# A change to a kernel

A Trainium2 kernel in raw Bass. Each change is traced through the code before it is run; then its result is given, and at the end why.

## The inputs

From the reference program:

~~~python
D_MODEL = 2048
BATCH = 1
SEQ = 1024
DEPTH = 1
D_MIX = D_MODEL
D_CONV = D_MIX // 2
CONV_GROUPS = 8
CONV_WIDTH = 31
D_SSD = D_MIX - D_CONV
SSD_HEAD_DIM = 64
SSD_HEADS = D_SSD // SSD_HEAD_DIM
SSD_GROUPS = 2
SSD_STATE = 128
SSD_CONV_WIDTH = 4
SSD_CHUNK = 128
SSD_XBC = D_SSD + 2 * SSD_GROUPS * SSD_STATE
D_IN_TOTAL = 2 * D_CONV + D_SSD + SSD_XBC + SSD_HEADS
N_EXPERTS = 32
N_EXPERT_GROUPS = 8
EXPERTS_PER_GROUP = N_EXPERTS // N_EXPERT_GROUPS
TOP_K = 2
D_EXPERT = 512
MOE_BLOCK = 128
EPS = 1e-6
kernel_name = "hymba_conformer_ssd_grouped_moe_adaln"
_drawn_inputs = setup_inputs
def setup_inputs(seed: int = 0) -> dict:
    key = jax.random.key(seed)
    ks = jax.random.split(key, 26)
    f32 = jnp.float32
    n = lambda k, s, sc: jax.random.normal(k, s, f32) * sc
    gn = SSD_GROUPS * SSD_STATE
    dt0 = jnp.exp(jax.random.uniform(ks[13], (DEPTH, SSD_HEADS), f32)
                  * (np.log(0.1) - np.log(1e-3)) + np.log(1e-3))
    return {
        "x": n(ks[0], (BATCH, SEQ, D_MODEL), 1.0),
        "c": n(ks[1], (BATCH, D_MODEL), 1.0),
        "w_mod": n(ks[2], (DEPTH, D_MODEL, 6 * D_MODEL), 0.5 * D_MODEL ** -0.5),
        "b_mod": n(ks[3], (DEPTH, 6 * D_MODEL), 0.02),
        "norm1_w": 1.0 + n(ks[4], (DEPTH, D_MODEL), 0.02),
        "w_in": n(ks[5], (DEPTH, D_MODEL, D_IN_TOTAL), D_MODEL ** -0.5),
        "conv_dw_w": n(ks[6], (DEPTH, CONV_WIDTH, D_CONV), CONV_WIDTH ** -0.5),
        "conv_dw_b": n(ks[7], (DEPTH, D_CONV), 0.02),
        "conv_ln_w": 1.0 + n(ks[8], (DEPTH, D_CONV), 0.02),
        "conv_ln_b": n(ks[9], (DEPTH, D_CONV), 0.02),
        "ssd_conv_w": n(ks[10], (DEPTH, SSD_CONV_WIDTH, SSD_XBC), SSD_CONV_WIDTH ** -0.5),
        "ssd_conv_b": n(ks[11], (DEPTH, SSD_XBC), 0.02),
        "a_log": jnp.log(jax.random.uniform(ks[12], (DEPTH, SSD_HEADS), f32, 1.0, 16.0)),
        "dt_bias": dt0 + jnp.log(-jnp.expm1(-dt0)),
        "d_skip": 1.0 + n(ks[14], (DEPTH, SSD_HEADS), 0.02),
        "ssd_norm_w": 1.0 + n(ks[15], (DEPTH, D_SSD), 0.02),
        "w_out": n(ks[16], (DEPTH, D_MIX, D_MODEL), D_MIX ** -0.5),
        "norm2_w": 1.0 + n(ks[17], (DEPTH, D_MODEL), 0.02),
        "w_router": n(ks[18], (D_MODEL, N_EXPERTS), D_MODEL ** -0.5),
        "router_bias": n(ks[19], (N_EXPERTS,), 0.01),
        "w_gate": n(ks[20], (DEPTH, N_EXPERTS, D_MODEL, D_EXPERT), D_MODEL ** -0.5),
        "w_up": n(ks[21], (DEPTH, N_EXPERTS, D_MODEL, D_EXPERT), D_MODEL ** -0.5),
        "w_down": n(ks[22], (DEPTH, N_EXPERTS, D_EXPERT, D_MODEL), D_EXPERT ** -0.5),
        "final_norm_w": 1.0 + n(ks[23], (D_MODEL,), 0.02),
    }
def setup_inputs(seed=0):
    import zlib
    import numpy as np
    out = dict(_drawn_inputs(seed))
    spreads = {}
    factors = {'norm1_w': 3.723,
     'conv_dw_b': 13.842,
     'conv_ln_w': 21.635,
     'conv_ln_b': 23.286,
     'ssd_conv_b': 10.229,
     'd_skip': 51.264,
     'ssd_norm_w': 18.681,
     'final_norm_w': 8.13,
     'norm2_w': 4.422}
    for name, (base, spread) in spreads.items():
        noise = np.random.default_rng([zlib.crc32(name.encode()), seed]).standard_normal(out[name].shape)
        drawn = base * np.exp(spread * noise) if base else spread * noise
        out[name] = __import__('jax').numpy.asarray(drawn.astype(out[name].dtype))
    for name, factor in factors.items():
        out[name] = (out[name] * factor).astype(out[name].dtype)
    return out
~~~

## The kernel

This version passes the check below. Parts that the changes do not touch are left out, as marked.

~~~python
from contextlib import ExitStack
import numpy as np
import concourse.bass as bass
from concourse import mybir
F32 = mybir.dt.float32
U32 = mybir.dt.uint32
I32 = mybir.dt.int32
F32R = mybir.dt.float32r
ALU = mybir.AluOpType
ACT = mybir.ActivationFunctionType
X = mybir.AxisListType.X
ds = bass.ds
P = 128
D = 2048
KT = D // P
SEQ = 1024
# ... lines 17 to 27 left out
E = 32
G = 8
FE = 512
FT = FE // P
BLK = 64
EG = E // G
PACK, SHIFT = 4, 6
MAX_ITEMS = 2 * SEQ // BLK + E - 1
# ... lines 36 to 41 left out
    def __init__(self, eng, sem, base=0):
        self.eng, self.sem, self.base, self.n = eng, sem, base, 0
# ... lines 44 to 47 left out
def hybrid_layer(nc, x, c, w_mod, b_mod, norm1_w, w_in, conv_dw_w, conv_dw_b, conv_ln_w, conv_ln_b,
# ... lines 49 to 52 left out
    w_gate, w_up, w_down = w_gate[0], w_up[0], w_down[0]
    def scratch(name, shape, dt=F32):
        return nc.dram_tensor(name, shape, dt, kind="Internal").ap()
# ... lines 56 to 67 left out
    def sem(name):
        assert name not in sems
        sems[name] = nc.alloc_semaphore(name=name)
        return sems[name]
# ... lines 72 to 81 left out
    with top:
        ps = top.enter_context(nc.psum_tensor("ps", [P, 8 * 512], F32))
        ident = sb(top, "ident", [P, P])
# ... lines 85 to 105 left out
        with ExitStack() as st:
# ... lines 107 to 190 left out
            PARTS = ((0, KT // 2), (KT // 2, 3 * KT // 4), (3 * KT // 4, KT))
# ... lines 192 to 207 left out
            ys_off = ys_at[0]
# ... lines 209 to 233 left out
            BANK_Y, BANK_O, BANK_X, BANK_C, BANK_T = 0, 1024, 2048, 3072, 3584
# ... lines 235 to 256 left out
            def ssd_sync(sp):
                def load(j):
                    cols = slice(j * P, (j + 1) * P)
                    if j >= 3:
                        sp.wait_ge(s_rel, 2 * j - 4)
                    sp.dma_start(csb[:, j % 3, :, :].rearrange("p h l -> p (h l)"),
                                 cst_d[H * j:H * j + H, :].rearrange("(a h) l -> a (h l)", a=1).broadcast_to((P, H * P))
                                 ).then_inc(s_csb[j % 3], 16)
                    if j >= 3:
                        sp.wait_ge(s_yo, j - 2)
                    if j > 0:
                        sp.dma_start(xc[:, j % 3, :, :], xbc_d[:, :, cols].rearrange("a p n -> p a n")).then_inc(s_ch[j % 3], 16)
                    if j >= 2:
                        sp.wait_ge(s_zt, j - 1)
                    sp.dma_start(zc[:, j % 2, :, :], zs_d[:, :, cols].rearrange("a p n -> p a n")).then_inc(s_zl[j % 2], 16)
# ... lines 272 to 374 left out
            def ssd_scalar(act):
                def copy_z(j):
# ... lines 377 to 379 left out
                    act.activation(zt[:, j % 2, :], ps[:, BANK_X:BANK_X + DS], ACT.Copy).then_inc(s_zc, 1)
# ... lines 381 to 435 left out
            def ssd_vector(dve):
# ... lines 437 to 447 left out
                def x_dt(j):
                    dve.wait_ge(s_xt, j + 1)
                    dve.wait_ge(s_xdd, j)
                    dve.tensor_tensor(xd[:], heads(ps[:, BANK_X:BANK_X + DS]), per_head(dtt, j), ALU.mult).then_inc(s_xd, 1)
# ... lines 452 to 457 left out
                for q in range(CT):
                    dve.tensor_scalar(diagd[:, q, :], ident[:], vecs[:, q, V_D:V_D + 1], None, ALU.mult).then_inc(s_dg, 1)
# ... lines 460 to 462 left out
                for j in range(TT):
# ... lines 464 to 471 left out
                    if j + 1 < TT:
                        dve.wait_ge(s_st, j + 1)
                        dve.wait_ge(s_b, j + 1)
                        dve.tensor_tensor(hst[:], hst[:], heads(ps[:, BANK_X:BANK_X + DS]), ALU.add).then_inc(s_hst, 1)
# ... lines 476 to 499 left out
            with nc.Block() as block:
                @block.sync
                def _(sp):
# ... lines 503 to 510 left out
                    for t in range(KT):
                        for v in range(2):
# ... lines 513 to 515 left out
                            sp.dma_start(dst, wm2_v[:, t, v * D:v * D + 1024]).then_inc(s_wm[m], 16)
                        if t in (KT // 2, KT // 2 + 2, KT // 2 + 4):
                            first((t - KT // 2) // 2)
                    for part in (1, 2):
                        for t in range(KT):
# ... lines 521 to 528 left out
                            c0 = PARTS[part][0] * P
# ... lines 530 to 537 left out
                    def load(r, q, col, it):
                        k = 2 * r + q
                        if not isinstance(col, int):
                            sp.lower_val(col * 4)
                        sp.wait_ge(s_wsp[k % 3], 2 * it + k // 3)
                        sp.dma_start(wraw_i[:, k % 3, :, :], wi_v[:, 8 * q:8 * q + 8, ds(col, P)]).then_inc(s_w[k % 3], 16)
# ... lines 544 to 552 left out
                def _(pool):
                    pool.memset(vrow[:], 0.0).then_inc(s_vz, 1)
                    pool.memset(ident[:], 0.0).then_inc(s_const, 1)
# ... lines 556 to 620 left out
                def first_proj(pe, r, part):
                    t0, t1 = PARTS[part]
                    pe.wait_ge(s_wsp[r], t0 // 8 + 1)
# ... lines 624 to 645 left out
                def _(pe):
# ... lines 647 to 667 left out
                    pe.transpose(ps[:, 2048:2048 + 3 * KT], mrow[:], ident[0:3 * KT, 0:3 * KT]).then_inc(s_vtr, 1)
                    def mod_columns(part):
                        t0, t1 = PARTS[part]
# ... lines 671 to 745 left out
                def act_z(act, it):
                    tile_done(act, 2, it)
                    act.wait_ge(s_u, it + 1)
                    act.activation(sg[:], ps[:, 2048:3072], ACT.Silu).then_inc(s_z, 1)
                    act.wait_ge(s_z, it + 1)
                    act.dma_start(zs_d[ds(it, 1), :, :].rearrange("a p n -> (a p) n"), sg[:]).then_inc(s_zs, 16)
# ... lines 752 to 755 left out
                def act_xbc(act, r, it):
# ... lines 757 to 759 left out
                    act.activation(sg[:], acc[:], ACT.Silu).then_inc(s_xo, 1)
# ... lines 761 to 763 left out
                def _(act):
                    act.dma_start(ccol[:], c.rearrange("a (p t) -> (a p) t", t=KT)).then_inc(s_cl, 16)
                    for n, src in enumerate((b_mod[0, 0:D], b_mod[0, D:2 * D], norm1_w[0])):
                        act.dma_start(mrow[n * KT:(n + 1) * KT, :], src.rearrange("(t p) -> t p", p=P)).then_inc(s_ml3, 16)
# ... lines 768 to 771 left out
                    for r, n, w, src in rows:
                        act.dma_start(vrow[r:r + n, 0:w], src).then_inc(s_vrow, 16)
                    act.dma_start(dsk[:], bcast(d_skip, H)).then_inc(s_vrow, 16)
                    act.wait_ge(s_cl, 16)
                    act.activation(cact[:], ccol[:], ACT.Silu).then_inc(s_cact, 1)
                    act.wait_ge(s_const, 10)
                    for g in range(2):
# ... lines 779 to 784 left out
                        act.activation(std[:, 4 * g:4 * g + 4], ssq[:, 4 * g:4 * g + 4], ACT.Sqrt, bias=epsc[:],
                                       scale=1.0 / D).then_inc(s_std, 1)
# ... lines 787 to 858 left out
                    for i in range(1, NB):
# ... lines 860 to 891 left out
                        else:
                            act.wait_ge(s_cb, XT)
                            act.activation(xc[:, 0, xbc_tile(XT - 1), :], acc[:, 0:P], ACT.Silu).then_inc(s_x6, 1)
# ... lines 895 to 987 left out
                def _(dve):
# ... lines 989 to 992 left out
                    def mod_piece(part, t):
                        for v in range(2):
                            src, m, turn = wm_piece(part, t, v)
# ... lines 996 to 1146 left out
        with ExitStack() as st:
# ... lines 1148 to 1172 left out
            HALF = 4 * KT
# ... lines 1174 to 1195 left out
            s_oa, s_of, s_res, s_sqp = (sem("out_tile_done"), sem("out_tile_scaled"), sem("residual_added"),
# ... lines 1197 to 1205 left out
            KORD = list(range(CT, 2 * CT)) + list(range(CT))
# ... lines 1207 to 1224 left out
                    return 4 * j + q
                return 4 * HT + (EARLIER.index((j - HT, q)) if q < 3 else len(EARLIER) + j - HT)
            def tbank(g):
# ... lines 1228 to 1237 stand in the diff
            h2_half = h2_d.rearrange("n (h c) -> (n h) c", h=2)
            def visit(o):
# ... lines 1240 to 1258 stand in the diff
                    at = place_at[0]
# ... lines 1260 to 1269 stand in the diff
            hot = place("hot", [P, 2 * TT, P], F32, 64 * KB)
            gp = place("gp", [P, D], F32, 72 * KB)
            hot2 = place("hot2", [P, 2 * TT, NI], F32, 80 * KB)
            val = place("val", [P, 2 * TT, 2, NI], F32, 85 * KB)
# ... lines 1274 to 1287 stand in the diff
            q1, q2, q3, q4, gs, keep = (t3(n, TT, G) for n in ("q1", "q2", "q3", "q4", "gs", "keep"))
            r1, r2 = t3("r1", TT), t3("r2", TT)
            f128, fid = t3("f128", P), t3("fid", TT, 2)
            wE, w8, thr = t3("wE", E), t3("w8", G), t3("thr", SEQ // BLK)
            pf, pside = t3("pf", 1), t3("pside", 1)
            i64, f64 = place("i64", [P, P], I32), t3("f64", P)
            tp = t3("tp", TT, E)
            cnt, nb, xinc, code = (t3(n, E) for n in ("cnt", "nb", "xinc", "code"))
            cmp16 = t3("cmp16", E, SEQ // BLK)
            first = t3("first", E)
            df = t3("df", TT, 2)
            ci = place("ci", [P, 2 * TT], I32)
            part_i = place("part_i", [P, 3, 2 * TT], I32)
# ... lines 1301 to 1314 stand in the diff
            s_guq = [sem(f"gate_up_quarter_done{q}") for q in range(4)]
            s_dt = [sem(f"down_part_done{t}") for t in range(FT)]
            s_xz, s_tix, s_oixc, s_xr2, s_xt2, s_xT = (
                sem("rows_zeroed"), sem("row_index_ready"), sem("out_index_ready"), sem("rows_loaded"),
                sem("rows_transposed"), sem("rows_evacuated"))
            s_gs, s_hb, s_hbt, s_hT, s_or, s_os = (
# ... lines 1321 to 1327 left out
            BANK_GU, BANK_D, BANK_X, BANK_H, BANK_G2 = 0, 512, 1536, 2560, 3072
            def last_item(eng):
                return eng.value_load(nitems_d[0:1, 0:1], min_val=E - 1, max_val=MAX_ITEMS - 1)
            def packed_word(eng, w):
                return eng.value_load(nitems_d[0:1, 2 + w:3 + w], min_val=0, max_val=(1 << SHIFT * PACK) - 1)
            def blocks_through(words, o):
                return (words[o // PACK] >> (SHIFT * (o % PACK))) & ((1 << SHIFT) - 1)
            with nc.Block() as block:
                def transposes(pe, j, q):
                    g = group(j, q)
                    pe.wait_ge(s_res, HT * (4 * (j // HT) + q) + j % HT + 1 if j >= HT else 3 * HT + j + 1)
                    if g >= 2:
                        pe.wait_ge(s_xe, g - 1)
                    for a in range(4):
                        last = pe.transpose(ps[:, tbank(g) + a * P:tbank(g) + (a + 1) * P],
                                            x1_tile(j)[:, (4 * q + a) * P:(4 * q + a + 1) * P], ident[:])
                    last.then_inc(s_xt, 1)
                def logits(pe, j, ts=range(KT), part=0):
                    pe.wait_ge(s_xe, group(j, ts[-1] // 4) + 1)
                    at = lcols(j, part)
                    for t in ts:
                        last = pe.matmul(ps[:, at:at + E], x1T_tile(j)[:, t * P:(t + 1) * P], wrs[:, t, :],
                                         start=(t == ts[0]), stop=(t == ts[-1]))
                    last.then_inc(s_lg, 1)
                def block_end(eng, b, j):
                    if j < HT - 1:
# ... lines 1354 to 1394 stand in the diff
                        n, k = (g // KT) % 4, KORD[g % KT]
                        if g >= 3:
                            sp.wait_ge(s_wos, g - 2)
                            sp.dma_start(wraw_o[:, g % 3, :], wo_v[:, k, n * 512:(n + 1) * 512]).then_inc(s_wo[g % 3], 16)
                        if g == 6:
                            sp.dma_start(g1row[:], bcast(b_mod[:, 2 * D:3 * D], D)).then_inc(s_g1b, 16)
                        if g == HALF - 6:
                            sp.wait_ge(s_rst, 64)
                            for v, src in enumerate((modr_d[0, :], modr_d[1, :], b_mod[0, 4 * D:5 * D], b_mod[0, 3 * D:4 * D],
                                                     norm2_w[0])):
                                sp.dma_start(mcol[v * KT:(v + 1) * KT, :], src.rearrange("(t p) -> t p", p=P)).then_inc(s_mcl, 16)
                            sp.dma_start(wr[:], w_router.rearrange("(t p) e -> p t e", p=P)).then_inc(s_wr, 16)
                        if g == HALF + 2:
                            sp.wait_ge(s_wou, HALF)
                            sp.dma_start(rows[:, 0, :], bcast(modr_d[0, :], D)).then_inc(s_ld[0], 16)
                        if g == HALF + 4:
                            sp.dma_start(h2a[:], bcast(b_mod[:, 4 * D:5 * D], D)).then_inc(s_ld[1], 16)
                        if g == HALF + 6:
                            sp.dma_start(x1T[:], bcast(norm2_w, D)).then_inc(s_ld[2], 16)
                        if g == HALF + 8:
                            sp.dma_start(rows[:, 1, :], bcast(modr_d[1, :], D)).then_inc(s_ld[3], 16)
                        if g == HALF + 12:
                            sp.wait_ge(s_scb, 2)
# ... lines 1418 to 1455 stand in the diff
                        sp.dma_start(x1_last(j), x1_d[j * P:(j + 1) * P, :]).then_inc(s_xf[j], 16)
                @block.gpsimd
                def _(pool):
                    def x_load(j):
                        pool.dma_start(x1_tile(j), x[j * P:(j + 1) * P, :]).then_inc(s_xr[j], 16)
                    def x1_store(j):
                        pool.wait_ge(s_res, 16 * (j // HT) + 12 + j % HT + 1)
# ... lines 1463 to 1467 left out
                    for r in range(2 * KT):
                        if r >= 2:
                            pool.wait_ge(s_gu, r - 1)
                        c0 = 5 * D + 1024 + r // KT * 512
                        pool.dma_start(gslot[:, r % 2, :], wm2_v[:, r % KT, c0:c0 + 512]).then_inc(s_gl[r % 2], 16)
# ... lines 1473 to 1495 left out
                    pool.wait_ge(s_res, 8 * HT)
                    pool.memset(xrow[:], 0.0).then_inc(s_xz, 1)
                    pool.wait_ge(s_gp, 32)
                    pool.dma_start(gp[0:1, :], b_mod[:, 5 * D:6 * D], accum_op=ALU.add).then_inc(s_gb, 16)
                    pool.wait_ge(s_its, 16)
                    def gather(i, col):
                        pool.tensor_copy(tix[:], col).then_inc(s_tix, 1)
                        pool.wait_ge(s_tix, i + 1)
                        pool.tensor_tensor(pace[:], ones[:, 0:1], ones[:, 0:1], ALU.mult)
                        pool.indirect_dma_start(out=xrow[:], out_offset=None, in_=h2_half,
# ... lines 1506 to 1512 stand in the diff
                        pool.indirect_dma_start(out=x1_half,
                                                out_offset=bass.IndirectOffsetOnAxis(ap=oixc[:], axis=0),
                                                in_=orow[:], in_offset=None,
                                                bounds_check=x_rows, oob_is_err=False, compute_op=ALU.add).then_inc(s_os, 16)
# ... lines 1517 to 1519 left out
                        pool.wait_ge(s_h2s[j], 16)
                    pool.wait_ge(s_gix, 1)
# ... lines 1522 to 1538 stand in the diff
                    for g in range(PIECES):
                        half, i, k, s = g // HALF, g % KT, KORD[g % KT], g % 3
                        pe.wait_ge(s_wos, g + 1)
# ... lines 1542 to 1544 left out
                        for j in range(HT):
                            if i == 0 and g > 0:
                                pe.wait_ge(s_of, HT * (g // KT - 1) + j + 1)
                            hi, lo = y[:, half, 0, j, k % CT, :], y[:, half, 1, j, k % CT, :]
# ... lines 1549 to 1566 left out
                        if g == HALF + 1:
                            pe.wait_ge(s_mcl, 80)
                            pe.wait_ge(s_rc, 4)
                            pe.transpose(ps[:, 3072:3072 + 5 * KT], mcol[0:5 * KT, :], ident[0:5 * KT, 0:5 * KT]).then_inc(s_mct, 1)
# ... lines 1571 to 1573 left out
                        for j in range(HT):
# ... lines 1575 to 1577 left out
                            elif g == xt_piece(j) + 4:
# ... lines 1579 to 1600 left out
                    pe.wait_ge(s_its, 16)
                    n_items = last_item(pe)
                    words = [packed_word(pe, 0)]
                    pe.wait_ge(s_gb, 16)
                    pe.wait_ge(s_gws, 1)
                    pe.wait_ge(s_ls, 2)
                    for n in range(2):
                        for half in range(2):
                            c0 = HALF_ROW * half + 512 * n
                            last = pe.matmul(ps[BLK * half:BLK * half + BLK, BANK_G2 + 512 * n:BANK_G2 + 512 * n + 512],
# ... lines 1611 to 1640 stand in the diff
                        act.dma_start(landing(t), ycv_d[t, :, :]).then_inc(s_yl[t], 16)
                    def round_y(t):
                        act.wait_ge(s_yl[t], 16)
# ... lines 1644 to 1647 left out
                    def squares(b, js=range(HT)):
                        for j in js:
                            jj = HT * (b // 4) + j
                            act.wait_ge(s_res, HT * b + j + 1)
# ... lines 1652 to 1655 left out
                    def std(half):
                        act.wait_ge(s_sq2, half + 1)
                        act.activation(std2[:, HT * half:HT * half + HT], ssq2[:, HT * half:HT * half + HT], ACT.Sqrt,
                                       bias=epsc[:], scale=1.0 / D).then_inc(s_std2, 1)
# ... lines 1660 to 1673 left out
                    def exp_logits(half):
                        act.wait_ge(s_ls, half + 1)
                        act.activation(rex[:, HT * half:HT * half + HT, :], lsum, ACT.Exp, scale=-1.0).then_inc(s_rex, 1)
# ... lines 1677 to 1726 left out
                    act.dma_start(nitems_d[:, :], nit[0:1, :]).then_inc(s_its, 16)
                    act.wait_ge(s_its, 16)
                    n_items = last_item(act)
                    act.wait_ge(s_g2, 1)
# ... lines 1731 to 1737 stand in the diff
                    for j in range(TT):
                        act.wait_ge(s_xf[j], 16)
                        if j >= 1:
# ... lines 1741 to 1743 left out
                        act.activation(rst3[:, j:j + 1], ssq3[:, j:j + 1], ACT.Sqrt, bias=epsc[:], scale=1.0 / D).then_inc(s_std3, 1)
# ... lines 1745 to 1752 left out
                def _(dve):
                    def scale_tile(b, j):
                        block_end(dve, b, j)
                        n = HT * b + j
                        if n >= 2:
                            dve.wait_ge(s_res, n - 1)
                        cols = slice(512 * (b % 4), 512 * (b % 4) + 512)
                        dve.tensor_tensor(tmp[:, j % 2, :], ps[:, 512 * j:512 * j + 512], g1row[:, cols], ALU.mult).then_inc(s_of, 1)
                    def add_tile(b, j):
                        jj = HT * (b // 4) + j
                        cols = slice(512 * (b % 4), 512 * (b % 4) + 512)
# ... lines 1764 to 1766 left out
                        dve.tensor_tensor(x1_tile(jj)[:, cols], x1_tile(jj)[:, cols], tmp[:, j % 2, :], ALU.add).then_inc(s_res, 1)
# ... lines 1768 to 1778 left out
                    def g2_row(r):
# ... lines 1780 to 1783 left out
                        src = gslot[:, r % 2, :]
                        if t == 0:
                            ins = dve.tensor_scalar(gacc[:], src, cact[:, 0:1], None, ALU.mult)
                        else:
                            dve.wait_ge(s_gu, r)
                            ins = dve.scalar_tensor_tensor(out=gacc[:], in0=src, scalar=cact[:, t:t + 1], in1=gacc[:],
# ... lines 1790 to 1810 left out
                    def bias_logits(half):
                        n = 2 * half
                        dve.wait_ge(s_lg, (HT, 3 * HT)[half])
# ... lines 1814 to 1819 left out
                        dve.wait_ge(s_lsa, half + 1)
# ... lines 1821 to 1829 left out
                    def reduce_squares(half):
                        dve.wait_ge(s_sqp, 16 * half + 16)
                        dve.tensor_reduce(ssq2[:, HT * half:HT * half + HT], ssqp[:, HT * half:HT * half + HT, :], X,
                                          ALU.add).then_inc(s_sq2, 1)
                    def rstd(half):
                        dve.wait_ge(s_std2, half + 1)
                        dve.reciprocal(rst2[:, HT * half:HT * half + HT], std2[:, HT * half:HT * half + HT]).then_inc(s_rst2, 1)
                        dve.wait_ge(s_rst2, half + 1)
# ... lines 1838 to 1918 left out
                    ts = lambda o, a, s1, s2, p0, p1=None: order(
                        dve.tensor_scalar(o, a, s1, s2, p0, p1) if p1 is not None else dve.tensor_scalar(o, a, s1, s2, p0))
                    red = lambda o, a, op: order(dve.tensor_reduce(o, a, X, op))
                    dve.wait_ge(s_res, 8 * HT)
# ... lines 1923 to 1991 left out
                    NT = SEQ // BLK
# ... lines 1993 to 1999 left out
                    ts(visits(code[:]), first[:].rearrange("p (c g) -> p c g", c=EG), float(SEQ), None, ALU.mult)
# ... lines 2001 to 2007 left out
                    ts(part_i[:, ROW, :], ci[:], BLK - 1, None, ALU.bitwise_and)
                    ts(part_i[:, NBLK, :], ci[:], 6, NT - 1, ALU.logical_shift_right, ALU.bitwise_and)
                    ts(part_i[:, FIRST, :], ci[:], 10, None, ALU.logical_shift_right)
# ... lines 2011 to 2020 left out
                    ts(nit[:, 0:1], xinc[:, E - 1:E], -1.0, None, ALU.add)
                    tt(pk4[:], xinc[:].rearrange("p (w a) -> p w a", a=PACK), pw[:, None, :].broadcast_to((P, E // PACK, PACK)), ALU.mult)
                    red(pk[:], pk4[:], ALU.add)
                    dve.tensor_copy(nit[:, 2:2 + E // PACK], pk[:]).then_inc(s_tab, 1)
                    dve.wait_ge(s_ids, 1)
                    vid = ps[:, 1024:1024 + NI]
                    ts(oz[:], vid, 0.0, float(NONE + 1), ALU.is_equal, ALU.mult)
                    order(dve.scalar_tensor_tensor(out=oid[:], in0=vid, scalar=-1.0, in1=oz[:], op0=ALU.add, op1=ALU.add))
                    dve.tensor_scalar(gix[:], oid[:], 2.0, pside[:], ALU.mult, ALU.add).then_inc(s_gix, 1)
                    dve.tensor_copy(gws[:], ps[:, 1024 + NI:1024 + 2 * NI]).then_inc(s_gws, 1)
                    def rows_out(j):
                        for a in range(2):
                            dve.wait_ge(s_xt2, 2 * j + a + 1)
                            dve.tensor_copy(xT[:, 4 * a:4 * a + 4, :, :].rearrange("p t h r -> p (t h r)"),
                                            ps[:, BANK_X + 512 * a:BANK_X + 512 * a + 512]).then_inc(s_xT, 1)
                    def hidden(j):
                        dve.wait_ge(s_gs, j + 1)
                        dve.tensor_tensor(hb[0:BLK, :], ps[0:BLK, BANK_GU:BANK_GU + FE], gsl[0:BLK, :], ALU.mult).then_inc(s_hb, 1)
                    def hidden_out(i):
                        dve.wait_ge(s_hbt, i + 1)
                        dve.tensor_copy(hidT[:].rearrange("p t r -> p (t r)"),
                                        ps[:, BANK_H:BANK_H + FT * BLK]).then_inc(s_hT, 1)
                    def out_rows(i):
                        dve.wait_ge(s_dt[FT - 1], i + 2)
# ... lines 2045 to 2066 stand in the diff
                    for j in range(TT):
                        dve.wait_ge(s_std3, j + 1)
                        order(dve.reciprocal(rst3[:, j:j + 1], rst3[:, j:j + 1]))
# ... lines 2070 to 2072 left out
_INS = ["x", "c", "w_mod", "b_mod", "norm1_w", "w_in", "conv_dw_w", "conv_dw_b", "conv_ln_w", "conv_ln_b",
        "ssd_conv_w", "ssd_conv_b", "a_log", "dt_bias", "d_skip", "ssd_norm_w", "w_out", "norm2_w",
        "w_router", "router_bias", "w_gate", "w_up", "w_down", "final_norm_w"]
_OUT = (1, SEQ, D)
def kernel(**inputs):
# ... lines 2078 to 2081 left out
    for name in _INS:
        a = np.ascontiguousarray(inputs[name])
        arrays[f"in_{name}_dram"] = a
        args.append(nc.dram_tensor(f"in_{name}_dram", a.shape, mybir.dt.from_np(a.dtype), kind="ExternalInput").ap())
    args.append(nc.dram_tensor("out_0_dram", _OUT, F32, kind="ExternalOutput").ap())
# ... lines 2087 to 2089 left out
~~~

## The check

Each version is built for the chip and then run in the instruction-level simulator with its race detector on. The run must end, and the outputs must be finite and agree with the reference within bounds. A version can fail by a data race, a semaphore race, a deadlock, NaN or inf, wrong values, a read of memory that it has not written, or a refusal by the build. The simulator fills memory that was never written with NaN and refuses most reads of bytes that still belong to an earlier tile. The race detector takes semaphore waits and drains, with what follows from them, as order. Queue order serves between TensorE's matmuls and transposes, except in the row-tile case below; on another engine it does not order a compute instruction's write after an earlier compute instruction's read, whatever the distance. It also counts as data races, when nothing orders them, two engines on one PSUM bank and 32-partition quadrant, reads included; two matmuls from different row tiles of one tiling mode into one bank and quadrant; and two Pool instructions in which different Q7 cores both read or both write the same 16 partitions, the cores being counted from each operand's start partition. A wait on an engine's compute instruction covers its earlier compute instructions. Most reads of SBUF or PSUM bytes last written under another tensor's name are refused, padding included.

## Change 1, to the kernel above

~~~diff
--- before.py
+++ after.py
@@ -1228,10 +1228,9 @@
                 return 2048 + 512 * (g % 2)
             def lcols(j, part=0):
                 return 3584 + E * j if j < HT else 3072 + E * (j - HT) + 128 * part
-            s_wg = [sem(f"gate_up_piece_loaded{m}") for m in range(8)]
-            s_wd = [sem(f"down_piece_loaded{t}") for t in range(FT)]
+            s_we = [sem(f"expert_piece_loaded{m}") for m in range(8 + FT)]
             we_gu = [w.rearrange("e (h c t) f -> e h c t f", h=2, t=KT // 2) for w in (w_gate, w_up)]
-            we_d = w_down.rearrange("e (p t) n -> e p t n", t=FT)
+            we_d = w_down.rearrange("e (a c t) n -> e a c t n", a=2, t=2)
             GATE, UP = 0, 1
             HALF_ROW = D // 2
             x1_half = x1_d.rearrange("n (h c) -> (n h) c", h=2)
@@ -1240,19 +1239,21 @@
                 return o % G * EG + o // G
             def k_tile(q, k):
                 return q % 2, q // 2 * 4 + k
-            def gu_slot(o, m):
-                return m // 4 * 8 + m % 4 + 4 * ((o + 1) % 2)
-            def load_gate_up(sp, o, m):
-                q, kind = m // 2, m % 2
-                h, t = k_tile(q, 0)
-                src = we_gu[kind][visit(o), h, :, t:t + 4, :].rearrange("c t f -> c (t f)")
+            NSLOT = 22
+            NP = 8 + FT
+            SLOT = [4, 5, 6, 7, 12, 13, 14, 15, 20, 21, 16, 17, 18, 19, 0, 1, 2, 3, 10, 11, 8, 9]
+            def slot(o, m):
+                return SLOT[(NP * o + m) % NSLOT]
+            def load(sp, o, m):
+                q, kind, h, t = m // 2, m % 2, m % 2, (m - 8) // 2
                 if o > 0:
-                    sp.wait_ge(s_wg[m], 16 * o)
-                sp.dma_start(ring[:, gu_slot(o, m), :], src).then_inc(s_wg[m], 16)
-            def load_down(sp, o, t):
-                if o > 0:
-                    sp.wait_ge(s_wd[t], 16 * o)
-                sp.dma_start(dring[:, t, :], we_d[visit(o), :, t, :]).then_inc(s_wd[t], 16)
+                    sp.wait_ge(s_we[m], 16 * o)
+                if m < 8:
+                    half, t0 = k_tile(q, 0)
+                    src = we_gu[kind][visit(o), half, :, t0:t0 + 4, :].rearrange("c t f -> c (t f)")
+                else:
+                    src = we_d[visit(o), h, :, t, :]
+                sp.dma_start(ring[:, slot(o, m), :], src).then_inc(s_we[m], 16)
             place_at = [0]
             def place(name, shape, dt=F32, at=None):
                 if at is None:
@@ -1260,10 +1261,7 @@
                     place_at[0] += (int(np.prod(shape[1:])) * 4 + 31) // 32 * 32
                 return nc.alloc_sbuf_tensor_at(name, shape, dt, offset=ys_off + at)
             KB = 1024
-            ring = place("ring", [P, 16, D], F32, 0)
-            dring = place("dring", [P, FT, D], F32, 128 * KB)
-            xrow = place("xrow", [P, HALF_ROW], F32, 160 * KB)
-            xT = place("xT", [P, KT // 2, 2, BLK], F32, 164 * KB)
+            ring = place("ring", [P, NSLOT, D], F32, 0)
             frow = place("frow", [P, D], F32, 96 * KB)
             x1f = place("x1f", [P, TT, D], F32, 0)
             junk3 = place("junk3", [P, D], F32, 128 * KB)
@@ -1274,14 +1272,21 @@
             i128 = place("i128", [P, P], I32, 94 * KB)
             ip = place("ip", [P, 1], I32, 95 * KB)
             iid = place("iid", [P, TT, 2], I32, 95 * KB + 256)
-            place_at[0] = 168 * KB
+            place_at[0] = NSLOT * 8 * KB
             gix, gws = place("gix", [P, NI], U32), place("gws", [P, NI])
             tix, oixc, pace = place("tix", [P, 1], U32), place("oixc", [P, 1], U32), place("pace", [P, 1])
             ssq3, rst3 = place("ssq3", [P, TT]), place("rst3", [P, TT])
+            nit = place("nit", [P, 2 + E // 4], I32)
+            TEMP_END = NSLOT * 8 + 19
+            xrow = place("xrow", [P, HALF_ROW], F32, TEMP_END * KB)
+            xT_at = place_at[0]
+            xT = place("xT", [P, KT // 2, 2, BLK])
             orow = place("orow", [P, HALF_ROW])
-            gsl, hb = place("gsl", [P, FE]), place("hb", [P, FE])
-            hidT = place("hidT", [P, FT, BLK])
+            gsl, hb = place("gsl", [P, FE // 2]), place("hb", [P, FE // 2])
+            hidT = place("hidT", [P, 2, 2, BLK])
             g2row = place("g2row", [P, HALF_ROW])
+            assert place_at[0] <= TEMP_END * KB
+            place_at[0] = xT_at
             def t3(name, a, b=None):
                 return place(name, [P, a] if b is None else [P, a, b])
             sgm, sel, msk, wv, o1, o2, ab = (t3(n, TT, E) for n in ("sgm", "sel", "msk", "wv", "o1", "o2", "ab"))
@@ -1301,14 +1306,13 @@
             part = t3("part", 3, 2 * TT)
             item = t3("item", 2 * TT)
             pw, pk4, pk = t3("pw", PACK), t3("pk4", E // 4, 4), t3("pk", E // 4)
-            nit = place("nit", [P, 2 + E // 4], I32)
             oid, oz = t3("oid", NI), t3("oz", NI)
             s_io, s_ab, s_pre, s_hot, s_ids, s_tab = (
                 sem("iotas_ready"), sem("choices_ready"), sem("prefix_done"),
                 sem("one_hots_ready"), sem("slot_ids_done"), sem("items_ready"))
             s_its, o_p5 = sem("items_stored"), sem("p5_order")
             s_gp, s_g2 = sem("g2_partials_loaded"), sem("g2_summed")
-            assert ys_off + place_at[0] <= 229368
+            assert place_at[0] <= TEMP_END * KB and ys_off + (TEMP_END + 4) * KB <= 229368
             s_gb = sem("g2_bias_added")
             s_gix, s_gws = sem("row_indices_ready"), sem("row_weights_ready")
             s_fr, s_xf = sem("final_w_loaded"), [sem(f"x1_reloaded{j}") for j in range(TT)]
@@ -1354,41 +1358,45 @@
                         eng.wait_ge(s_oa, (HT - 1) * b + j + 1)
                     else:
                         eng.wait_ge(s_wou, KT * (b + 1))
-                def gate_up(pe, j, par, v):
-                    pe.wait_ge(s_hb, j + 1)
+                def gate_up(pe, j, o):
                     for q in range(4):
                         if q % 2 == 0:
                             pe.wait_ge(s_xT, 2 * j + q // 2 + 1)
-                        for kind in (UP, GATE):
-                            pe.wait_ge(s_wg[2 * q + kind], 16 * v)
+                        for kind in (GATE, UP):
+                            pe.wait_ge(s_we[2 * q + kind], 16 * o + 16)
+                        s = slot(o, 2 * q)
+                        assert slot(o, 2 * q + 1) == s + 1
                         for k in range(4):
                             h, t = k_tile(q, k)
-                            for kind in (UP, GATE):
-                                rows_ = slice(0, BLK) if kind == UP else slice(BLK, 2 * BLK)
-                                last = pe.matmul(ps[rows_, BANK_GU:BANK_GU + FE], xT[:, t, h, :],
-                                                 ring[:, gu_slot(par, 2 * q + kind), FE * k:FE * k + FE],
-                                                 start=(q + k == 0), stop=(q + k == 6))
+                            for a in range(2):
+                                c0 = FE * k + FE // 2 * a
+                                last = pe.matmul(ps[BLK * a:BLK * a + BLK, BANK_GU:BANK_GU + FE], xT[:, t, h, :],
+                                                 ring[:, s:s + 2, c0:c0 + FE // 2], start=(q + k == 0), stop=(q + k == 6))
                         last.then_inc(s_guq[q], 1)
-                def down(pe, v):
-                    for t in range(FT):
-                        pe.wait_ge(s_wd[t], 16 * v)
+                def down(pe, j, o):
+                    for d in range(FT):
+                        t, h = d // 2, d % 2
+                        if h == 0:
+                            pe.wait_ge(s_hT, 2 * j + t + 1)
+                        pe.wait_ge(s_we[8 + d], 16 * o + 16)
                         for n in range(2):
-                            for half in range(2):
-                                c0 = HALF_ROW * half + 512 * n
-                                last = pe.matmul(ps[BLK * half:BLK * half + BLK, BANK_D + 512 * n:BANK_D + 512 * n + 512],
-                                                 hidT[:, t, :], dring[:, t, c0:c0 + 512], start=(t == 0), stop=(t == FT - 1))
-                        last.then_inc(s_dt[t], 1)
-                def transpose_rows(pe):
+                            for a in range(2):
+                                c0 = HALF_ROW * a + 512 * n
+                                last = pe.matmul(ps[BLK * a:BLK * a + BLK, BANK_D + 512 * n:BANK_D + 512 * n + 512],
+                                                 hidT[:, t, h, :], ring[:, slot(o, 8 + d), c0:c0 + 512],
+                                                 start=(d == 0), stop=(d == FT - 1))
+                        last.then_inc(s_dt[d], 1)
+                def transpose_rows(pe, ts):
                     v = xrow[:].rearrange("p (c t) -> p t c", t=KT // 2)
-                    for t in range(KT // 2):
+                    for t in ts:
                         last = pe.transpose(ps[:, BANK_X + t * P:BANK_X + (t + 1) * P], v[:, t, :], ident[:])
                         if t % 4 == 3:
                             last.then_inc(s_xt2, 1)
-                def transpose_hidden(pe):
-                    v = hb[0:BLK, :].rearrange("p (m t) -> p t m", t=FT)
-                    for t in range(FT):
-                        last = pe.transpose(ps[:, BANK_H + t * BLK:BANK_H + (t + 1) * BLK], v[:, t, :], ident[0:BLK, 0:BLK])
-                    last.then_inc(s_hbt, 1)
+                def transpose_hidden(pe, j):
+                    pe.wait_ge(s_hb, j + 1)
+                    v = hb[:].rearrange("p (c t) -> p t c", t=2)
+                    for t in range(2):
+                        pe.transpose(ps[:, BANK_H + t * P:BANK_H + (t + 1) * P], v[:, t, :], ident[:]).then_inc(s_hbt, 1)
                 @block.sync
                 def _(sp):
                     for g in range(PIECES):
@@ -1418,38 +1426,43 @@
                             sp.dma_start(h2a[:], bcast(b_mod[:, 3 * D:4 * D], D)).then_inc(s_ld[4], 16)
                     sp.wait_ge(s_wou, PIECES)
                     for m in range(8):
-                        load_gate_up(sp, 0, m)
+                        load(sp, 0, m)
+                    sp.wait_ge(s_res, 8 * HT)
+                    for m in range(8, 10):
+                        load(sp, 0, m)
                     sp.wait_ge(s_h2p, 16 * HT)
                     sp.wait_ge(s_gst, 32)
                     for h, src in enumerate((modp_d[CHUNKS - 1, :, :], modg_d[:, :])):
                         sp.dma_start(gp[:, 1024 * h:1024 * h + 1024], src).then_inc(s_gp, 16)
                     for j in range(HT, TT):
                         sp.wait_ge(s_h2s[j], 16)
-                    for t in range(FT):
-                        load_down(sp, 0, t)
+                    for m in range(10, 12):
+                        load(sp, 0, m)
+                    for m in range(2):
+                        load(sp, 1, m)
                     sp.wait_ge(s_hs, 3 * HT)
                     for j in range(HT, TT):
                         sp.wait_ge(s_x1[j], 16)
-                    for m in range(4):
-                        load_gate_up(sp, 1, m)
+                    for m in range(2, 6):
+                        load(sp, 1, m)
                     sp.wait_ge(s_ids, 1)
                     sp.wait_ge(s_g2, 1)
-                    for m in range(4, 8):
-                        load_gate_up(sp, 1, m)
+                    for m in range(6, 10):
+                        load(sp, 1, m)
                     sp.wait_ge(s_its, 16)
                     n = last_item(sp)
                     words = [packed_word(sp, w) for w in range(E // PACK)]
-                    for o in range(1, E):
-                        through = blocks_through(words, o - 1)
-                        if o + 1 < E:
-                            for m in range(8):
-                                if m % 2 == 0:
-                                    sp.wait_ge(s_guq[m // 2], through)
-                                load_gate_up(sp, o + 1, m)
-                        for t in range(FT):
-                            sp.wait_ge(s_dt[t], through + 1)
-                            load_down(sp, o, t)
-                    sp.wait_ge(s_guq[3], blocks_through(words, E - 2))
+                    def released(r):
+                        o, m = r // NP, r % NP
+                        if m >= 8:
+                            sp.wait_ge(s_dt[m - 8], blocks_through(words, o))
+                        elif m % 2 == 0 or r == 0:
+                            sp.wait_ge(s_guq[m // 2], blocks_through(words, o))
+                    for r in range(NSLOT, NP * E):
+                        released(r - NSLOT)
+                        load(sp, r // NP, r % NP)
+                    free = max(r for r in range(NP * E) if SLOT[r % NSLOT] == 12)
+                    released(free)
                     sp.dma_start(frow[:], bcast(final_norm_w, D)).then_inc(s_fr, 16)
                     sp.wait_ge(s_os, 16 * n + 16)
                     for j in range(TT):
@@ -1506,7 +1519,7 @@
                                                 in_offset=bass.IndirectOffsetOnAxis(ap=tix[:], axis=0),
                                                 bounds_check=x_rows, oob_is_err=False).then_inc(s_xr2, 16)
                     def scatter(i):
-                        pool.wait_ge(s_or, i + 3)
+                        pool.wait_ge(s_or, i + 1)
                         pool.tensor_copy(oixc[:], gix[:, ds(i, 1)]).then_inc(s_oixc, 1)
                         pool.wait_ge(s_oixc, i + 1)
                         pool.tensor_tensor(pace[:], ones[:, 0:1], ones[:, 0:1], ALU.mult)
@@ -1522,17 +1535,15 @@
                     gather(0, gix[:, 0:1])
                     pool.wait_ge(s_xt2, 2)
                     gather(1, gix[:, 1:2])
-                    pool.wait_ge(s_xt2, 4)
-                    gather(2, gix[:, 2:3])
                     n = last_item(pool)
                     for j in range(TT):
                         pool.wait_ge(s_x1[j], 16)
                     with pool.Fori(0, n) as i:
-                        pool.wait_ge(s_xt2, 2 * i + 6)
-                        gather(i + 3, gix[:, ds(i + 3, 1)])
+                        pool.wait_ge(s_xt2, 2 * i + 4)
+                        gather(i + 2, gix[:, ds(i + 2, 1)])
                         scatter(i)
                     scatter(n)
-                    pool.wait_ge(s_xr2, 16 * n + 48)
+                    pool.wait_ge(s_xr2, 16 * n + 32)
                     pool.wait_ge(s_os, 16 * n + 16)
                 @block.tensor
                 def _(pe):
@@ -1611,30 +1622,22 @@
                                              ones[:, 0:BLK], gp[:, c0:c0 + 512], start=True, stop=True)
                     last.then_inc(s_g2, 1)
                     pe.wait_ge(s_xr2, 16)
-                    transpose_rows(pe)
-                    def block_of(j, o, b):
-                        gate_up(pe, j, o % 2, o + 1)
-                        transpose_hidden(pe)
-                        pe.wait_ge(s_xr2, 16 * j + 32)
-                        transpose_rows(pe)
-                        pe.wait_ge(s_hT, j + 1)
-                        pe.wait_ge(s_or, j + 1)
-                        down(pe, 1 if o == 0 else o + ((b + MAX_ITEMS) >> SHIFT))
+                    transpose_rows(pe, range(8))
+                    pe.wait_ge(s_g2, 2)
                     begin = 0
                     for o in range(E):
                         if o % PACK == PACK - 2 and o + 2 < E:
                             words.append(packed_word(pe, o // PACK + 1))
                         end = blocks_through(words, o)
                         with pe.Fori(0, end - begin) as b:
-                            block_of(begin + b, o, b)
+                            j = begin + b
+                            gate_up(pe, j, o)
+                            pe.wait_ge(s_xr2, 16 * j + 32)
+                            transpose_rows(pe, range(7))
+                            transpose_hidden(pe, j)
+                            transpose_rows(pe, range(7, 8))
+                            down(pe, j, o)
                         begin = end
-                    pe.wait_ge(s_g2, 2)
-                    pe.wait_ge(s_hb, n_items + 2)
-                    pe.transpose(ps[:, BANK_G2:BANK_G2 + P], ident[:], ident[:])
-                    transpose_hidden(pe)
-                    pe.wait_ge(s_hT, n_items + 2)
-                    pe.wait_ge(s_or, n_items + 2)
-                    down(pe, E)
                 @block.scalar
                 def _(act):
                     for t in range(2):
@@ -1731,7 +1734,7 @@
                     act.activation(g2row[:], ps[:, BANK_G2:BANK_G2 + HALF_ROW], ACT.Copy).then_inc(s_g2, 1)
                     def silu_gate(i):
                         act.wait_ge(s_guq[3], i + 1)
-                        act.activation(gsl[0:BLK, :], ps[BLK:2 * BLK, BANK_GU:BANK_GU + FE], ACT.Silu).then_inc(s_gs, 1)
+                        act.activation(gsl[:], ps[:, BANK_GU:BANK_GU + FE // 2], ACT.Silu).then_inc(s_gs, 1)
                     with act.Fori(0, n_items) as i:
                         silu_gate(i)
                     silu_gate(n_items)
@@ -2045,22 +2048,36 @@
                         dve.wait_ge(s_os, 16 * i)
                         dve.scalar_tensor_tensor(out=orow[:], in0=ps[:, BANK_D:BANK_D + HALF_ROW], scalar=gws[:, ds(i, 1)],
                                                  in1=g2row[:], op0=ALU.mult, op1=ALU.mult).then_inc(s_or, 1)
-                    dve.memset(hb[0:BLK, :], 0.0).then_inc(s_hb, 1)
-                    dve.memset(orow[:], 0.0).then_inc(s_or, 2)
                     dve.wait_ge(s_gws, 1)
                     dve.wait_ge(s_its, 16)
                     n_items = last_item(dve)
+                    def rows_out(j):
+                        for a in range(2):
+                            dve.wait_ge(s_xt2, 2 * j + a + 1)
+                            dve.tensor_copy(xT[:, 4 * a:4 * a + 4, :, :].rearrange("p t h r -> p (t h r)"),
+                                            ps[:, BANK_X + 512 * a:BANK_X + 512 * a + 512]).then_inc(s_xT, 1)
+                    def hidden(j):
+                        dve.wait_ge(s_gs, j + 1)
+                        dve.tensor_tensor(hb[:], ps[:, BANK_GU + FE // 2:BANK_GU + FE], gsl[:], ALU.mult).then_inc(s_hb, 1)
+                    def hidden_out(j):
+                        for t in range(2):
+                            dve.wait_ge(s_hbt, 2 * j + t + 1)
+                            dve.tensor_copy(hidT[:, t, :, :].rearrange("p h r -> p (h r)"),
+                                            ps[:, BANK_H + t * P:BANK_H + (t + 1) * P]).then_inc(s_hT, 1)
+                    def out_rows(i):
+                        dve.wait_ge(s_dt[FT - 1], i + 1)
+                        dve.wait_ge(s_os, 16 * i)
+                        dve.scalar_tensor_tensor(out=orow[:], in0=ps[:, BANK_D:BANK_D + HALF_ROW], scalar=gws[:, ds(i, 1)],
+                                                 in1=g2row[:], op0=ALU.mult, op1=ALU.mult).then_inc(s_or, 1)
                     rows_out(0)
-                    hidden_out(0)
-                    rows_out(1)
-                    hidden(0)
                     dve.wait_ge(s_g2, 2)
                     with dve.Fori(0, n_items) as i:
-                        hidden_out(i + 1)
-                        rows_out(i + 2)
-                        hidden(i + 1)
+                        hidden(i)
+                        hidden_out(i)
+                        rows_out(i + 1)
                         out_rows(i)
-                    hidden_out(n_items + 1)
+                    hidden(n_items)
+                    hidden_out(n_items)
                     out_rows(n_items)
                     order = Order(dve, o_p7)
                     dve.wait_ge(s_fr, 16)
~~~

### Trace

1. Hunks in order.
- Semaphores `s_wg`, `s_wd` become `s_we[0..11]`; the `w_down` view becomes `(a c t)`.
- `SLOT`, `slot`, `load` replace two loaders: one ring of 22 slots of 8 KiB.
- `ring` grows to 176 KiB and `dring` goes; `xrow` moves to 195 KiB. `xT`, `orow`, `gsl`, `hb`, `hidT`, `g2row` now share bytes with the routing temporaries; `gsl`, `hb` and `hidT` change shape. `nit` moves out of the temporaries.
- The limit assert changes.
- PE: `gate_up` splits FE over partition halves; `down` uses `hidT[:, t, h, :]`; `transpose_hidden` makes two 128x128 transposes, each raising `s_hbt`; `transpose_rows` takes a range.
- SP: a new load schedule and `released`.
- Pool: one gather less ahead; the `s_or` offset goes from 3 to 1.
- PE loop: no dummy block, and no `s_or` wait.
- ACT: silu over 128 partitions by 256 columns.
- DVE: new helper versions and a new order.

2. Is `SLOT` sound? The 22 entries are 0..21, each once. 12o+2q is even and so is 22, so a gate/up pair always lands on entries such as (4,5), (12,13), (20,21), (10,11), and `assert slot(o, 2 * q + 1) == s + 1` holds.

3. Do the first loads enter free bytes? o=0, m=0..7 go to slots 4-7 and 12-15, as before, after `s_wou`. m=8,9 go to slots 20,21 (160-176 KiB) after `s_res` reaches 8*HT; the tenants of 164-176 KiB from the earlier stage stand in unprinted lines. m=10,11 and (1,0),(1,1) take 16-19, at the point where the old down pieces went. (1,2..5) take 0-3 and (1,6..9) take 10,11,8,9, both behind the old waits. `gp` (slot 9) is read before `s_g2` reaches 1, and `hot`, `hot2`, `val` before `s_ids`.

4. Does the steady ring hold? r=22 waits on `s_guq[0]` for expert 0's blocks, then overwrites piece 0. r=23 releases piece 1, whose m=1 is odd, and reuses the wait just made for the pair. r=30 releases piece 8 on `s_dt[0]`. Last, r=383 releases r=361 = (30,1), already covered. The last piece (31,11) needs only (30,1) freed, so there is no cycle. `free` = 374+4 = 378 = (31,6), which waits on `s_guq[3]` for all blocks before `frow` enters slot 12. `x1f` and the later tail wait for `s_os` at 16n+16.

5. Space: from 176 KiB, the late buffers take 4096+4096+1024+1024+1024+4096 = 15360 bytes. 19 KiB is 19456, leaving 4096 for `gix`, `gws`, `nit` and the small ones; with NI about 64 these take about 1 KiB. The temporaries total about 15.7 KiB, which also fits. `ys_off` is not printed, so the final assert cannot be summed.

6. Can `g2row` or `xT` overwrite a live temporary? ACT writes `g2row` after `s_g2` reaches 1. PE makes that increment after `s_gws`, whose DVE copy follows the last use of `oid` and `oz`. DVE itself writes `xT` later still. Closed by `pe.wait_ge(s_gws, 1)`.

7. Index algebra. Output rows 64a..64a+63 hold features 256a+c, gate in columns 0-255 and up in 256-511, since GATE is the even slot. `hb` [128,256] viewed with t=2 transposes to [c, (a r)] for feature 256a+2c+t. `we_d[visit(o), h, :, t, :]` gives row 256h+2c+t, and d=2t+h matches m=8+d. The values agree. The moving operand is [128,2,256], 512 columns, one bank, and each 64-row output occupies its own quadrants with its own `start`.

8. Is `down` without `s_or` racing the read of BANK_D? DVE order is `hidden_out(i)`, `rows_out(i+1)`, `out_rows(i)`, `hidden_out(i+1)`. PE's `down(j)` waits for `s_hT` at 2j+1, an increment after `out_rows(j-1)`, so that read is covered. In the other direction, `hidT` is rewritten after `s_dt[3]` reached j. BANK_GU is rewritten only after `s_xT` reaches 2j+3, past `hidden(j)`.

9. Rows: the transposes t=0..3 lie in columns 1536-2047 (bank 3) and t=4..7 in 2048-2559 (bank 4), and `s_xt2` rises once per bank. DVE reading bank 3 while PE fills bank 4 is clean.

10. Does the hidden transpose show the same care? PE runs `pe.transpose(ps[:, BANK_H + t * P:...], v[:, t, :], ident[:]).then_inc(s_hbt, 1)` for t=0 and 1 with nothing between. BANK_H is 2560, so t=0 writes columns 2560-2687 and t=1 writes 2688-2815. Bank 5 is 2560-3071, hence both are in one bank, and on all four quadrants.

11. DVE side, j=0: `dve.wait_ge(s_hbt, 2 * j + t + 1)` gives 1 for t=0, then `tensor_copy` reads 2560-2687. `s_hbt` is 1 as soon as the first transpose completes. PE's second transpose waits for nothing of DVE: its only wait, `s_hb` at 1, stands before both. So PE writes bank 5 while DVE reads bank 5, on the same partitions, unordered. The Trainium skill's page on PSUM says that two engines in one bank and quadrant collide even at disjoint columns. The old code raised `s_hbt` once, after all its transposes, so this pair is new. A middle trip j=10 is alike: threshold 21 frees the copy while transpose 22 is open.

12. Could another edge order them? The transpose of t=1 precedes `transpose_rows(pe, range(7, 8))` and `down`; `down`'s `s_hT` wait comes after it. On DVE, the copy for t=0 precedes the wait for 2j+2. No path leads from either instruction to the other.

13. Counts: gathers 0..n+1 give 16(n+2), matching both PE's last `16 * j + 32` and Pool's final wait. `xrow` is refilled after `s_xt2` reaches 2i+4, when row set i+1 is fully transposed. DVE waits for `s_os` at 16i, and scatter i waits for `s_or` at i+1. No deadlock appears.

14. Weighing: the ring, algebra and counts hold, and the earlier tenants under slots 20-21 remain unseen. The bank-5 overlap of the second hidden transpose with the first DVE copy is unordered on every trip, beginning with block 0. The forecast is a reported data race on that PSUM bank; a build refusal over an unseen space sum or operand shape is much less likely.

Verdict before the run: it fails with a data race (chance of passing: 4 in 100).

### Result

The version failed with a data race.

~~~text
PsumBankConflict: PSUM bank conflict (core 0): DVE READ(ps) and the earlier PE WRITE(ps) both use PSUM bank 5, partitions 0-31, and nothing orders them: the earlier instruction is PE instruction #6093 and engine DVE is only synchronized with PE instructions through #6092.
Prior Instruction I-10165 :  PE Matmult out=[dt.float32@ps_set+2688:[[4096, 128], [1, 128]]] in=[dt.float32@ident_set:[[128, 128], [1, 128]], dt.float32@hb_6219_set+1:[[256, 128], [2, 128]]] start_tensor_calc=True stop_tensor_calc=True is_transpose=True tile_size=(128, 128) tile_position=(0, 0)  update:S[hidden_transposed]++1
Current Instruction I-15123 : DVE TensorCopy wait:S[hidden_transposed]>=R[DVE_tmp_15120] out=[dt.float32@hidT_6220_set:[[256, 128], [1, 128]]] in=[dt.float32@ps_set+2560:[[4096, 128], [1, 128]]]  update:S[hidden_evacuated]++1
~~~

## Trying a fix

Steps 10 to 12 found it: PE #6093 is the `t=1` transpose writing column 2688, while DVE I-15123, synchronized through #6092, reads column 2560 in bank 5. Separate banks keep both early releases; after `s_g2` reaches 2, `BANK_G2` is free for `t=1`.

~~~diff
--- before.py
+++ after.py
@@ -1397,5 +1397,5 @@
                     v = hb[:].rearrange("p (c t) -> p t c", t=2)
                     for t in range(2):
-                        pe.transpose(ps[:, BANK_H + t * P:BANK_H + (t + 1) * P], v[:, t, :], ident[:]).then_inc(s_hbt, 1)
+                        pe.transpose(ps[:, BANK_H + 512 * t:BANK_H + 512 * t + P], v[:, t, :], ident[:]).then_inc(s_hbt, 1)
                 @block.sync
                 def _(sp):
@@ -2064,5 +2064,5 @@
                             dve.wait_ge(s_hbt, 2 * j + t + 1)
                             dve.tensor_copy(hidT[:, t, :, :].rearrange("p h r -> p (h r)"),
-                                            ps[:, BANK_H + t * P:BANK_H + (t + 1) * P]).then_inc(s_hT, 1)
+                                            ps[:, BANK_H + 512 * t:BANK_H + 512 * t + P]).then_inc(s_hT, 1)
                     def out_rows(i):
                         dve.wait_ge(s_dt[FT - 1], i + 1)
~~~

The transposes now use banks 5 and 6, so the first copy overlaps only a bank 6 write. Before the loop, PE waits until ACT has read bank 6. Each later transpose pair waits on `s_hb`, an increment after the previous copies. No count or SBUF size changes. The main risk is a second fault hidden behind block 0, in the ring's later trips or in memory shared with left-out code. A pass is likely. Chance of passing: 84 in 100.

The patched version passed the check.

The run confirms that the bank 5 conflict is gone and no other fault is reported; the patched version was not run on a chip. The patch cures the fault: both early releases stay, and no wait is added. What it takes is part of a bank left idle after the g2 read. "overlaps only a bank 6 write" is false: `transpose_rows(pe, range(7, 8))`, in bank 4, may also run during that copy.

## Why change 1 failed

The deciding rule, in the check and on the Trainium skill's PSUM page, is bank and quadrant: disjoint columns do not help. Before the change, `last.then_inc(s_hbt, 1)` came after every transpose of the block, so no copy could start early.

A run on a chip could go wrong if the write and the read overlap in time (not run): the PSUM page reports status 1004 and wrong data for a colliding TensorE write and VectorE read.

The trace in hindsight. Steps 10 to 12 decided it and hold.

Step 5 is false in "The temporaries total about 15.7 KiB": the printed shapes give 15648 bytes (15.3 KiB) with NI at 64, and at most 15776 bytes (15.4 KiB), since `hot2` between 80 and 85 KiB holds NI to 80. It still fits.

Step 5's open sum over `ys_off` is settled, because the kernel built and ran. Step 3 left the earlier tenants under slots 20-21 to lines not printed; the patched version keeps that schedule and was not faulted. No second fault was named.

To carry over. When one semaphore increment after a group of PE writes to PSUM is split into one per write, check that each write still to come waits for the read freed by the earlier increment, or lies in another bank or quadrant than that read; disjoint columns are not enough.
